# A change to a kernel

A Trainium2 kernel in raw Bass. Each change is traced through the code before it is run; then its result is given, and at the end why.

## The inputs

From the reference program:

~~~python
D_MODEL = 1024
BATCH = 1
SEQ = 512
DEPTH = 2
DEC_BATCH = 8
DEC_SEQ = 1
PAST_LEN = 256
PAGE_SIZE = 128
N_PAGES = PAST_LEN // PAGE_SIZE
HEAD_DIM = 64
W_A = D_MODEL // 2
W_B = D_MODEL - W_A
H_A = W_A // HEAD_DIM
H_B = W_B // HEAD_DIM
H_IDX = 4
D_IDX = 64
TOPK_MAX = 256
D_FF = 4 * D_MODEL
ROPE_THETA = 10000.0
EPS = 1e-6
Q_BLOCK = 128
RET_CHUNK = 128
COL_SIZES = (W_A, W_A, W_A, H_IDX * D_IDX, D_IDX, H_IDX, W_B, W_B, W_B, W_B)
N_IN = sum(COL_SIZES)
kernel_name = "hymba_dsa_retention_decoder_step"
F32 = jnp.float32
_drawn_inputs = setup_inputs
def setup_inputs(seed: int = 0) -> dict:
    key = jax.random.key(seed)
    ks = jax.random.split(key, 20)
    used = DEC_BATCH * N_PAGES
    n_pool = used + max(1, used // 4)
    nrm = jax.random.normal
    def gain(k, shape):
        return 1.0 + 0.05 * nrm(k, shape, F32)
    page_table = jax.random.permutation(ks[0], n_pool)[:used].reshape(DEC_BATCH, N_PAGES).astype(jnp.int32)
    return {
        "x_prompt": nrm(ks[1], (BATCH, SEQ, D_MODEL), F32),
        "x_sample": nrm(ks[2], (DEC_BATCH, DEC_SEQ, D_MODEL), F32),
        "cache_k": nrm(ks[3], (DEPTH, n_pool, PAGE_SIZE, H_A, HEAD_DIM), F32),
        "cache_v": nrm(ks[4], (DEPTH, n_pool, PAGE_SIZE, H_A, HEAD_DIM), F32),
        "cache_kidx": nrm(ks[5], (DEPTH, n_pool, PAGE_SIZE, D_IDX), F32),
        "state_ret": nrm(ks[6], (DEPTH, DEC_BATCH, H_B, HEAD_DIM, HEAD_DIM), F32),
        "page_table": page_table,
        "w_in": nrm(ks[7], (DEPTH, D_MODEL, N_IN), F32) * D_MODEL ** -0.5,
        "w_out": nrm(ks[8], (DEPTH, D_MODEL, D_MODEL), F32) * D_MODEL ** -0.5,
        "g_ret": gain(ks[9], (DEPTH, W_B)),
        "g_mix_pre": gain(ks[10], (DEPTH, D_MODEL)),
        "g_mix_post": gain(ks[11], (DEPTH, D_MODEL)),
        "g_ffn_pre": gain(ks[12], (DEPTH, D_MODEL)),
        "g_ffn_post": gain(ks[13], (DEPTH, D_MODEL)),
        "w_up": nrm(ks[14], (DEPTH, D_MODEL, D_FF), F32) * D_MODEL ** -0.5,
        "w_down": nrm(ks[15], (DEPTH, D_FF, D_MODEL), F32) * D_FF ** -0.5,
    }
def setup_inputs(seed=0):
    import zlib
    import numpy as np
    out = dict(_drawn_inputs(seed))
    spreads = {}
    factors = {}
    for name, (base, spread) in spreads.items():
        noise = np.random.default_rng([zlib.crc32(name.encode()), seed]).standard_normal(out[name].shape)
        drawn = base * np.exp(spread * noise) if base else spread * noise
        out[name] = __import__('jax').numpy.asarray(drawn.astype(out[name].dtype))
    for name, factor in factors.items():
        out[name] = (out[name] * factor).astype(out[name].dtype)
    return out
~~~

## The kernel

This version passes the check below. Parts that the changes do not touch are left out, as marked.

~~~python
import numpy as np
import concourse.bass as bass
from concourse import mybir
from contextlib import ExitStack
F32 = mybir.dt.float32
I32 = mybir.dt.int32
ALU = mybir.AluOpType
ACT = mybir.ActivationFunctionType
AX_X = mybir.AxisListType.X
D = 1024
DEPTH = 2
SEQ = 512
NB = 8
PAGE = 128
NPAGES = 2
PAST = PAGE * NPAGES
L = PAST + 1
HD = 64
NH = 8
NI = 4
# ... lines 21 to 24 left out
HALVES = (slice(0, SEQ // 2), slice(SEQ // 2, TOK))
# ... lines 26 to 30 left out
W = 512
W_IDX = NI * HD + HD + NI
# ... lines 33 to 35 left out
SLOTS = 4
# ... lines 37 to 42 left out
BLOCKED = (4, 5, 6)
# ... lines 44 to 62 left out
def parts_of(c):
    return len(BLOCKS) if c in BLOCKED else TILES
def done_base(c):
    return sum(parts_of(m) for m in range(c))
def read_base(c):
    return sum(1 if m in BLOCKED else TILES for m in range(c))
# ... lines 69 to 73 left out
def block_cost(c, i):
    if c in BLOCKED:
        return 8 if BLOCKS[i] else 4
    return 16 if tile_order(c)[i] < NT else 4
def head_steps(c, i):
# ... lines 79 to 81 left out
    n = ATT_BLOCKS.index((c, i))
# ... lines 83 to 122 left out
def product_number(q, n):
    return PRODUCTS.index((q, n)) + 1
def product_last(q):
    return max(product_number(q, n) for n in ROLES)
def sum_number(q, n):
    return SUMS.index((q, n)) + 1
def bank_before(q, n):
    found, bank = None, BANKS[q][ROLES[n]]
    for a, b in PRODUCTS[0:PRODUCTS.index((q, n))]:
        if BANKS[a][ROLES[b]] == bank:
            found = a, ROLES[b]
    return None if found == (q, ROLES[n]) else found
def opens(n):
    return n in (1, 4, 5, 6)
def unit_of(q):
    kind, half, i = STAGES[q]
    u = U_FFN + 2 * half * U_UP
    return [u + i] if kind == "up" else [u + U_UP + 2 * i, u + U_UP + 2 * i + 1]
def quad(q, which):
    kind, half, i = STAGES[q]
    return {"11": (2 * i, 0), "12": (2 * i, 1), "21": (2 * i + 1, 0), "22": (2 * i + 1, 1)}[which]
def adds_up(q):
    return STAGES[q][0:2] == ("down", 1)
def down_ready(q, which):
    p = STAGES[q][2]
    if p < 2:
        return 4 * p + ("11", "22", "21", "12").index(which) + 1
    return 9 + ("11", "21", "22", "12").index(which) // 2 * 4 + {"11": 2 * p - 4, "21": 2 * p - 3, "22": p - 2, "12": p}[which]
PER_LAYER = dict(
# ... lines 152 to 158 stand in the diff
    ssc_read=1, sbias_ready=1, smx_ready=2, sp_ready=2, om_ready=2, att_read=32, p_ready=32, gate_ready=5,
    kbd_ready=4, attm_ready=8, sbd_ready=4, qtd_ready=3, o_read=5, gvar_ready=5, b_ready=5, sret_ready=1, sopart=1,
    rstd_ready=6, x_ready=32, hn_ready=16, ht_ready=16, u2_ready=24, u3_ready=24, c22_ready=24, c21_ready=24,
    c12_ready=24, ft_ready=64, c11_dve=4, dn_ready=16, knew_done=8, gain_ready=5, osq_ready=5,
    pads_ready=2, sq_used=54, s_ready=96, kidx_in=256, gains_in=32, state_in=16, out_ki=32, out_k=32, out_v=32,
    out_r=48, bounce=64, bounce_o=16, w_slot0=208, w_slot1=208, w_slot2=224, w_slot3=224, c_slot0=128, c_slot1=128,
    c_slot2=128, c_slot3=128)
def item_bank(n):
    return n % 2
def square_first(norm, h, k):
    return [s for s in SQUARES if s[0:2] == (norm, h)][0] == (norm, h, k)
def square_direct(norm, h, k):
    return (norm, h) == (4, 1) and k in (4, 6)
def squares_of(layer):
    return [s for s in SQUARES if s[0] < 5 or layer < DEPTH - 1]
def square_number(layer, norm, h, k):
    order = squares_of(layer)
    n = order.index((norm, h, k)) + 1
    return n, sum(1 for s in order[0:n] if not square_first(*s) and not square_direct(*s))
def counter():
    n = {}
    def up(sem):
        n[sem.num] = n.get(sem.num, 0) + 1
        return n[sem.num]
    return n, up
def build(nc, x, w_idx, w_all, gains, g_first, g_ret, cache_k, cache_v, cache_ki, state, pages, tab_cos, tab_sin,
# ... lines 185 to 187 left out
    with ctx:
# ... lines 189 to 193 left out
        wring = [sb(f"wring{i}", [P, UNIT]) for i in range(SLOTS)]
        BIG = 4 * TILES * W + 3 * 4 * SEQ
        FFT, SUM_AT, SUM_SET = (KD + FT) * TOK, BIG + 2368, 1024
        arena = sb("arena", [P, BIG + CSLOTS * 4 * L + 3 * W + 256 + 384 + 512])
# ... lines 198 to 244 left out
        cs1, cs2 = quarter(kbd_flat, 0), quarter(kbd_flat, 2 * W)
# ... lines 246 to 288 left out
        def sem(name):
            s = ctx.enter_context(nc.semaphore(name))
            if name in PER_LAYER:
                per_layer[s.num] = PER_LAYER[name]
            return s
# ... lines 294 to 305 left out
        last_upd = sem("last_upd")
        y_mm = sem("y_mm")
        y_read = sem("y_read")
        sq_ready = sem("sq_ready")
        sq_used = sem("sq_used")
        stat_mm = sem("stat_mm")
        std_ready = sem("std_ready")
        rstd_ready = sem("rstd_ready")
        tok_mm = sem("tok_mm")
        tok_std = sem("tok_std")
        rtok_ready = sem("rtok_ready")
        h_ready = sem("h_ready")
        proj_done = sem("proj_done")
        proj_read = sem("proj_read")
        proj_p1 = sem("proj_p1")
        proj_c11 = sem("proj_c11")
        proj_p5 = sem("proj_p5")
        proj_u2 = sem("proj_u2")
        proj_u3 = sem("proj_u3")
        proj_c22 = sem("proj_c22")
        proj_c12 = sem("proj_c12")
        proj_c21 = sem("proj_c21")
        proj_scaled = sem("proj_scaled")
        in_sums = sem("in_sums")
        chunk_sums = sem("chunk_sums")
        rope_done = sem("rope_done")
        tr_mm = sem("tr_mm")
        tr_read = sem("tr_read")
        ts_mm = sem("ts_mm")
        ts_read = sem("ts_read")
        dot_mm = sem("dot_mm")
        dot_read = sem("dot_read")
        comb_done = sem("comb_done")
        sdot_mm = sem("sdot_mm")
        srelu_done = sem("srelu_done")
        wx_ready = sem("wx_ready")
        wm_mm = sem("wm_mm")
        wm_ready = sem("wm_ready")
        ssc_mm = sem("ssc_mm")
        ssc_read = sem("ssc_read")
        sbias_ready = sem("sbias_ready")
        bias_ready = sem("bias_ready")
        knew_done = sem("knew_done")
        cache_used = sem("cache_used")
        smx_ready = sem("smx_ready")
        sp_exp = sem("sp_exp")
        sp_ready = sem("sp_ready")
        spt_mm = sem("spt_mm")
# ... lines 354 to 367 left out
        sig_ready = sem("sig_ready")
# ... lines 369 to 416 left out
        w_slot = [sem(f"w_slot{i}") for i in range(SLOTS)]
# ... lines 418 to 430 left out
        def block_read(c, i):
            if c in BLOCKED and BLOCKS[i]:
                taken = {1: proj_p1, 2: proj_c11, 6: proj_u2, 5: proj_p5, 7: proj_u3, 3: proj_c12, 4: proj_c21}[BLOCKS[i]]
                return taken, BLOCKED.index(c) + 1
            return proj_read, read_base(c) + (1 if c in BLOCKED else i + 1)
# ... lines 436 to 442 left out
        def chunk_block(c, which):
            a, b = int(which[0]) - 1, int(which[1]) - 1
            v = wring[(2 * c + b) % SLOTS][:].rearrange("p (k n) -> p k n", n=W)
            return v[:, :, a * 2 * P:(a + 1) * 2 * P]
        def tokens_of(c):
            return {4: zr[1], 5: zr[0], 6: gate}[c]
        def quad_of(c, which):
            a, b = int(which[0]) - 1, int(which[1]) - 1
            return tokens_of(c)[:, 2 * b:2 * b + 2, a * 2 * P:(a + 1) * 2 * P]
        def product_bank(c, n):
            return ps[:, bank_of(c, BLOCKS.index(n)), 0:W].rearrange("p (t n) -> p t n", t=2)
        def product_at(c, n):
            return done_base(c) + BLOCKS.index(n) + 1
        def past(s):
            return now[0] * per_layer.get(s.num, 0)
        def unit_used(u):
            if u < U_PROJ:
                return proj_done, done_base(u // 2 + 1)
# ... lines 461 to 476 left out
        def early_block(q, which):
            v = wring[(U_PROJ + U_OUT + q // 2) % SLOTS][:].rearrange("p (i b j n) -> p i b j n", i=2, b=2, n=P)
            return v[:, q % 2, int(which[1]) - 1]
        def block_at(q, which):
            units = unit_of(q)
            a, b = int(which[0]) - 1, int(which[1]) - 1
            if len(units) == 1:
                v = wring[units[0] % SLOTS][:].rearrange("p (a b j n) -> p a b j n", a=2, b=2, n=P)
                return v[:, a, b]
            return wring[units[a] % SLOTS][:].rearrange("p (j b n) -> p b j n", b=2, n=P)[:, b]
        @block.sync
        def _(sp):
# ... lines 489 to 497 left out
            for l in range(DEPTH):
# ... lines 499 to 501 left out
                def unit(u):
                    if u >= SLOTS:
                        sm, v = unit_used(u - SLOTS)
                        sp.wait_ge(sm, past(sm) + v)
                    elif l:
                        sp.wait_ge(st_mm, past(st_mm) - PER_LAYER["st_mm"] + unit_used(UNITS - SLOTS + u)[1])
                    if U_PROJ + U_OUT <= u < U_FFN:
                        first = U_PROJ + U_OUT + 2 * (u - U_PROJ - U_OUT) - 2
                        src = w_all[l:l + 1, first:first + 2, :, 0:UNIT // 2].rearrange("a b p n -> p (a b) n")
                        dst = wring[u % SLOTS][:].rearrange("p (i n) -> p i n", i=2)
                    else:
                        at = u - 2 if u < U_FFN else u - 2 - U_HALF
                        src, dst = w_all[l:l + 1, at:at + 1].rearrange("a b p n -> (a b p) n"), wring[u % SLOTS][:]
                    sp.dma_start(dst, src).then_inc(w_slot[u % SLOTS], 16)
                def cache_tile(i):
# ... lines 517 to 519 left out
                    for j in range(NPAGES):
                        pid = page[b * NPAGES + j]
                        if i < NB:
                            src = cache_k[l:l + 1, bass.ds(pid, 1)].rearrange("a b (h p) k -> p (a b h) k", p=P)
                            dst = c[:].rearrange("p (h k) -> p h k", k=L)[:, :, j * PAGE:(j + 1) * PAGE]
                        else:
                            src = cache_v[l:l + 1, bass.ds(pid, 1)].rearrange("a b k n -> (a b k) n")
                            dst = c[:, j * W:(j + 1) * W]
                        sp.dma_start(dst, src).then_inc(c_slot[i % CSLOTS], 16)
                if l:
                    for u in range(2):
                        sp.wait_ge(st_mm, past(st_mm) - PER_LAYER["st_mm"] + unit_used(UNITS - SLOTS + u)[1])
# ... lines 532 to 577 left out
        def _(pe):
            mm = nc.tensor.matmul
            counts, up = counter()
            def unit_here(u):
                if u < 2 and now[0]:
                    pe.wait_ge(next_w[u], 16 * now[0])
                if u >= 2:
                    pe.wait_ge(w_slot[u % SLOTS], past(w_slot[u % SLOTS]) + 16 * (u // SLOTS + (u % SLOTS >= 2)))
# ... lines 586 to 607 left out
            def first_chunk():
                for k in range(KD):
# ... lines 610 to 613 left out
                    for t in range(NT):
                        last = mm(ps[:, bank_of(0, t), 0:W_IDX], h_feat[:, k, token_cols(t)], wt, start=(k == 0), stop=(k == KD - 1))
                        if k == KD - 1:
                            last.then_inc(proj_done, 1)
# ... lines 618 to 621 left out
            def sample_tile(c, i, k):
                wt = wring[(2 * c + k // 4) % SLOTS]
# ... lines 624 to 628 left out
            def project(c, between):
                width = W if c else W_IDX
                for i, t in enumerate(tile_order(c)):
                    if c == 0 and now[0] == 0 and t < NT:
                        continue
                    if i == 0:
                        unit_here(2 * c)
                    if bank_taken(c, i):
                        taken, value = bank_taken(c, i)
                        pe.wait_ge(taken, past(taken) + value)
                    for k in range(KD):
                        if i == 0 and k == 4:
                            unit_here(2 * c + 1)
                        if c == 0 and now[0] and t in (0, SEQ // 2 // P):
                            pe.wait_ge(h_ready, past(h_ready) - 2 * KD + (KD if t else 0) + k + 1)
                        if t < NT:
                            wt = wring[(2 * c + k // 4) % SLOTS][:, (k % 4) * width:(k % 4 + 1) * width]
                            last = mm(ps[:, bank_of(c, i), 0:width], h_feat[:, k, token_cols(t)], wt,
                                      start=(k == 0), stop=(k == KD - 1))
                        else:
                            last = sample_tile(c, i, k)
                        if k < KD - 1:
                            between(i, k)
                    last.then_inc(proj_done, 1)
                    between(i, KD - 1)
            def project_blocks(c, between):
                q = BLOCKED.index(c)
                for i, n in enumerate(BLOCKS):
                    if i < 2:
                        unit_here(2 * c + i)
# ... lines 659 to 673 stand in the diff
                        t, j = divmod(k, 4)
                        low, high = slice(t * P, (t + 1) * P), slice((t + 2) * P, (t + 3) * P)
                        if n == 0:
                            last = sample_tile(c, i, k)
                        else:
                            a = {1: chunk_block(c, "11"), 2: chunk_block(c, "12"), 3: chunk_block(c, "12"),
                                 4: chunk_block(c, "22"), 5: cs1, 6: cs2, 7: chunk_block(c, "21")}[n][:, j, :]
                            b = {1: h_feat[:, j, low], 2: h_feat[:, 4 + j, low], 3: h_feat[:, 4 + j, high], 4: in4[:, j, low],
                                 5: (last_in1 if c == 6 else in1)[:, j, low], 6: in2[:, j, low], 7: in3[:, j, low]}[n]
                            last = mm(product_bank(c, n)[:, t, :], b, a, start=(opens(n) and k == 0), stop=(j == 3),
                                      skip_group_check=True)
                        if k < KD - 1:
                            between(i, k)
                    last.then_inc(proj_done, 1)
                    between(i, KD - 1)
            def transpose_group(z, c0, c1):
                g = counts.get(tr_mm.num, 0) - past(tr_mm)
                if g >= 2:
                    pe.wait_ge(tr_read, past(tr_read) + g - 1)
                for t in range(NT):
                    last = nc.tensor.transpose(ps[0:c1 - c0, 4 + g % 2, t * P:(t + 1) * P], z[:, t, c0:c1], idn[:])
                last.then_inc(tr_mm, 1)
# ... lines 696 to 712 left out
            def beside_q(i, k):
# ... lines 714 to 721 left out
                if 1 <= i <= 3 and k % 4 == 1:
                    j = 4 * (i - 1) + k // 2
                    b, h = 1 + j // NI, j % NI
                    if j == 0:
                        pe.wait_ge(tr_read, past(tr_read) + 3)
                    else:
                        pe.wait_ge(dot_read, past(dot_read) + j)
# ... lines 729 to 732 left out
                if (i, k) == (3, KD - 1):
                    pe.wait_ge(kidx_in, past(kidx_in) + 16 * NB * NPAGES)
                    pe.wait_ge(ts_read, past(ts_read) + 1)
# ... lines 736 to 739 left out
            def beside_k(i, k):
# ... lines 741 to 745 left out
                if (i, k) == (0, KD - 1):
                    pe.wait_ge(wm_ready, past(wm_ready) + 1)
                    pe.wait_ge(srelu_done, past(srelu_done) + 1)
# ... lines 749 to 751 left out
                if (i, k) == (1, KD - 1):
                    pe.wait_ge(rope_done, past(rope_done) + 2 * TILES)
                    pe.wait_ge(dot_read, past(dot_read) + 3 * NI)
# ... lines 755 to 759 left out
            def beside_v(i, k):
                if (i, k) == (1, KD - 1):
                    pe.wait_ge(rope_done, past(rope_done) + 3 * TILES)
                    pe.wait_ge(ts_read, past(ts_read) + 2)
# ... lines 764 to 785 left out
            def attend(i):
# ... lines 787 to 801 left out
                if i < NT * NH and i % 2 == 0:
                    b, h = divmod(i, NH)
                    if i == 0:
                        pe.wait_ge(tr_read, past(tr_read) + 11)
# ... lines 806 to 825 left out
            def beside_qb(i, k):
                if (i, k) == (0, 3):
                    sample_scores(1)
                if (i, k) == (1, 5):
                    pe.wait_ge(ssc_read, past(ssc_read) + 1)
                    pe.wait_ge(ts_read, past(ts_read) + 3)
# ... lines 832 to 910 left out
            def beside_vb(i, k):
# ... lines 912 to 918 left out
                if (i, k) == (1, 5):
                    pe.wait_ge(tr_read, past(tr_read) + 19)
# ... lines 921 to 930 left out
            def item(n):
# ... lines 932 to 935 left out
                for k in range(KD):
                    last = mm(ps[:, item_bank(n), 0:span(h)], wring[u % SLOTS][:, (m % 2 * KD + k) * P:(m % 2 * KD + k + 1) * P],
# ... lines 938 to 1050 left out
        def _(act):
# ... lines 1052 to 1068 left out
            for dst, src in loads:
                act.dma_start(dst, src).then_inc(const_in, 16)
            act.wait_ge(zeroed, 1)
            act.wait_ge(first_h, KD)
            def square(norm, h, k, src):
                number, added = square_number(now[0], norm, h, k)
                if square_first(norm, h, k):
                    if norm > 2:
                        act.wait_ge(stat_mm, past(stat_mm) + {(3, 0): 1, (3, 1): 3, (4, 0): 2, (4, 1): 4, (5, 0): 5, (5, 1): 6}[norm, h])
                    dst = ssum[:, HALVES[h]]
                elif square_direct(norm, h, k):
                    dst = direct_square(k)
                else:
                    if added >= 3:
                        act.wait_ge(sq_used, past(sq_used) + added - 2)
                    dst = sqr[added % 2][:, 0:span(h)]
                nc.scalar.activation(dst, src, ACT.Square).then_inc(sq_ready, 1)
# ... lines 1086 to 1113 left out
            def evacuate(c, i):
                t = NT if c in BLOCKED else tile_order(c)[i]
# ... lines 1116 to 1118 left out
                act.wait_ge(proj_done, past(proj_done) + done_base(c) + i + 1)
                if c in (3, 7):
                    dst, sc = v_tok[0:r, t, :], 0
                elif c in BLOCKED:
                    dst, sc = tokens_of(c)[0:r, t, :], (1 if c == 5 else 0)
                else:
# ... lines 1125 to 1127 left out
                    dst, sc = raw[m % 3][0:r, 0:(W if c else W_IDX - NI)], 0
                pieces = sample_cols(c) if t == NT else [(0, W if c else W_IDX)]
                for g, (c0, c1) in enumerate(pieces):
# ... lines 1131 to 1137 left out
                    nc.scalar.activation(dst[:, c0:c1], ps[rr, bank_of(c, i), 0:c1 - c0], ACT.Copy,
                                         scale=rtok[rr, sc, t:t + 1]).then_inc(done, 1)
                    act.wait_ge(done, up(done))
            def gate_sigmoid(n):
# ... lines 1142 to 1144 left out
                act.wait_ge(proj_done, past(proj_done) + product_at(6, 7))
                nc.scalar.activation(e, gate[0:r, t, :], ACT.Sigmoid).then_inc(sig_ready, 1)
                act.wait_ge(sig_ready, up(sig_ready))
            def take_p1(c):
                if c == 5:
                    act.wait_ge(out_k, past(out_k) + 32)
                act.wait_ge(proj_done, past(proj_done) + product_at(c, 1))
                nc.scalar.activation(quad_of(c, "21"), product_bank(c, 1), ACT.Copy).then_inc(proj_p1, 1)
                act.wait_ge(proj_p1, up(proj_p1))
            def take_p5(c):
                act.wait_ge(proj_done, past(proj_done) + product_at(c, 5))
                nc.scalar.activation(quad_of(c, "22"), product_bank(c, 5), ACT.Copy).then_inc(proj_p5, 1)
                act.wait_ge(proj_p5, up(proj_p5))
            def scaled(c, which, src, done):
                a, b = int(which[0]) - 1, int(which[1]) - 1
                for e in range(2):
                    t = 2 * b + e
                    sm = done if e else act_step
                    nc.scalar.activation(quad_of(c, which)[:, e, :], src[:, e, :], ACT.Copy,
                                         scale=rtok[:, 1 if c == 5 else 0, t:t + 1]).then_inc(sm, 1)
                    act.wait_ge(sm, up(sm))
            def take_first(c):
                act.wait_ge(proj_done, past(proj_done) + product_at(c, 2))
                scaled(c, "11", product_bank(c, 2), proj_c11)
            def scale_quad(c, which, summed):
                act.wait_ge(summed, past(summed) + BLOCKED.index(c) + 1)
                scaled(c, which, quad_of(c, which), proj_scaled)
# ... lines 1172 to 1180 left out
            def beside(c, i, s):
# ... lines 1182 to 1185 left out
                if (c, i, s) == (5, 1, 0):
# ... lines 1187 to 1189 left out
                    scale_quad(4, "21", proj_c21)
# ... lines 1191 to 1194 left out
                if (c, i, s) == (6, 0, 1):
                    scale_quad(5, "21", proj_c21)
# ... lines 1197 to 1202 left out
            def take_groups(dsts):
                for d in dsts:
                    act.wait_ge(tr_mm, counts.get(tr_read.num, 0) + 1)
                    src = ps[:, 4 + (counts.get(tr_read.num, 0) - past(tr_read)) % 2, :]
                    if d is kdup:
# ... lines 1208 to 1210 left out
                        nc.scalar.activation(kdup[HD:P], keys, ACT.Copy).then_inc(tr_read, 1)
                        act.wait_ge(tr_read, up(tr_read))
                    else:
                        nc.scalar.activation(d, src, ACT.Copy).then_inc(tr_read, 1)
                        act.wait_ge(tr_read, up(tr_read))
# ... lines 1216 to 1275 left out
            def relu_square(q, which, summed, done):
                m, h = quad(q, which)
# ... lines 1278 to 1283 left out
            def final_square(q, which):
                m, h = quad(q, which)
                act.wait_ge(dn_ready, past(dn_ready) + down_ready(q, which))
                square(4, h, m, osb[:, m, HALVES[h]])
            for l in range(DEPTH):
# ... lines 1289 to 1301 left out
                nc.scalar.activation(kit[:, :, PAST], ps[0:HD, 7, NI * NB:(NI + 1) * NB], ACT.Copy).then_inc(ts_read, 1)
                act.wait_ge(ts_read, up(ts_read))
                act.dma_start(ki_out[bass.ds(l, 1)].rearrange("a (t p) n -> p (a t) n", p=P), zr[0][:, 0:NT, NI * HD:(NI + 1) * HD]).then_inc(out_ki, 16)
                act.dma_start(kis_out[bass.ds(l, 1)].rearrange("a p n -> (a p) n"), zr[0][0:NB, NT, NI * HD:(NI + 1) * HD]).then_inc(out_ki, 16)
                for j in range(3 * NI):
# ... lines 1307 to 1310 left out
                    nc.scalar.activation(s_sb[j % 2][:, 0:(b + 1) * P], ps[:, 4 + j % 2, 0:(b + 1) * P], ACT.Relu).then_inc(dot_read, 1)
                    act.wait_ge(dot_read, up(dot_read))
# ... lines 1313 to 1315 left out
                nc.scalar.activation(rs[:], ps[:, 2:4, 0:L], ACT.Relu).then_inc(srelu_done, 1)
                act.wait_ge(srelu_done, up(srelu_done))
# ... lines 1318 to 1328 left out
                nc.scalar.activation(qs[HD:P, :, 1:104:34], q_s[HD:P], ACT.Copy).then_inc(ts_read, 1)
                act.wait_ge(ts_read, up(ts_read))
# ... lines 1331 to 1336 left out
                nc.scalar.activation(kTs[:], ps[:, 7, 0:4 * NB].rearrange("p (h b) -> p h b", b=NB), ACT.Copy).then_inc(ts_read, 1)
                act.wait_ge(ts_read, up(ts_read))
# ... lines 1339 to 1368 left out
                scale_quad(6, "21", proj_c21)
# ... lines 1370 to 1517 left out
        def _(dve):
# ... lines 1519 to 1521 left out
            for k in range(1, KD):
# ... lines 1523 to 1525 left out
                v.tensor_tensor(ssum[:], ssum[:], (pt_sbw[1][:, 0:TOK], p_sbw[1])[k % 2][:], ALU.add).then_inc(first_sum, 1)
# ... lines 1527 to 1535 left out
            def inverse(h, dst):
                dve.wait_ge(std_ready, counts.get(rstd_ready.num, 0) + 1)
                v.reciprocal(dst[:, HALVES[h]], std[:, HALVES[h]]).then_inc(rstd_ready, 1)
                dve.wait_ge(rstd_ready, up(rstd_ready))
            def rope(c, i):
                nh = NH if c else NI + 1
                t, r = i, rows(i)
                if c in BLOCKED:
                    if t < NT:
                        dve.wait_ge(proj_scaled, past(proj_scaled) + 3 * BLOCKED.index(c) + (3 if t < 2 else 2))
# ... lines 1546 to 1564 left out
                v.tensor_tensor(zt, zt, rope_tmp[0:r, 0:nh * HD], ALU.add).then_inc(rope_done, 1)
                dve.wait_ge(rope_done, up(rope_done))
            def chunk_u2(c):
                dve.wait_ge(proj_p1, past(proj_p1) + BLOCKED.index(c) + 1)
                dve.wait_ge(proj_done, past(proj_done) + product_at(c, 6))
                v.tensor_tensor(quad_of(c, "12"), product_bank(c, 6), quad_of(c, "21"), ALU.add).then_inc(proj_u2, 1)
                dve.wait_ge(proj_u2, up(proj_u2))
            def chunk_u3(c):
                dve.wait_ge(proj_done, past(proj_done) + product_at(c, 7))
                v.tensor_tensor(quad_of(c, "21"), product_bank(c, 7), quad_of(c, "21"), ALU.add).then_inc(proj_u3, 1)
                dve.wait_ge(proj_u3, up(proj_u3))
            def chunk_c22(c):
                dve.wait_ge(proj_p5, past(proj_p5) + BLOCKED.index(c) + 1)
                v.tensor_tensor(quad_of(c, "22"), quad_of(c, "22"), quad_of(c, "21"), ALU.add).then_inc(proj_c22, 1)
                dve.wait_ge(proj_c22, up(proj_c22))
            def chunk_c12(c):
                dve.wait_ge(proj_done, past(proj_done) + product_at(c, 3))
                v.tensor_tensor(quad_of(c, "12"), product_bank(c, 3), quad_of(c, "12"), ALU.add).then_inc(proj_c12, 1)
                dve.wait_ge(proj_c12, up(proj_c12))
            def chunk_c21(c):
                dve.wait_ge(proj_done, past(proj_done) + product_at(c, 4))
                v.tensor_tensor(quad_of(c, "21"), quad_of(c, "21"), product_bank(c, 4), ALU.subtract).then_inc(proj_c21, 1)
                dve.wait_ge(proj_c21, up(proj_c21))
            def combine(j):
                b, h = 1 + j // NI, j % NI
                dve.wait_ge(dot_read, past(dot_read) + j + 1)
# ... lines 1591 to 1594 left out
                else:
                    v.scalar_tensor_tensor(sc[b], r, wi[:, b, h:h + 1], sc[b], ALU.mult, ALU.add).then_inc(comb_done, 1)
                    dve.wait_ge(comb_done, up(comb_done))
                if h == NI - 1:
                    v.tensor_tensor(sc[b][:, b * P:(b + 1) * P], sc[b][:, b * P:(b + 1) * P], causal_bias[:], ALU.add).then_inc(dve_step, 1)
# ... lines 1600 to 1609 left out
            def masked_max(i):
# ... lines 1611 to 1615 left out
                v.tensor_tensor_reduce(out=s_sb[c][:, 0:n], in0=ps[:, 4 + c, 0:n], in1=masks[b],
                                       scale=-ATT_SCALE, scalar=3e38, op0=ALU.add, op1=ALU.min,
                                       accum_out=neg_mx[:, c:c + 1]).then_inc(att_read, 1)
                dve.wait_ge(att_read, up(att_read))
            def attend(i):
                if i < NT * NH and i % 2 == 0:
                    masked_max(i)
                    masked_max(i + 1)
                if 1 <= i <= NT * NH:
                    j = i - 1
                    n, c = (j // NH + 1) * P, j % 2
                    dve.wait_ge(p_exp, past(p_exp) + j + 1)
                    v.reciprocal(rinv[:, c:c + 1], rsum[:, j % P_SLOTS:j % P_SLOTS + 1]).then_inc(dve_step, 1)
                    dve.wait_ge(dve_step, up(dve_step))
                    p = p_sb[j % P_SLOTS][:, 0:n]
                    v.tensor_scalar(p, p, rinv[:, c:c + 1], None, ALU.mult).then_inc(p_ready, 1)
                    dve.wait_ge(p_ready, up(p_ready))
            def gate_mult(n):
                t = GATE_ORDER[n]
                r = rows(t)
                dve.wait_ge(sig_ready, past(sig_ready) + n + 1)
                dve.wait_ge(gain_ready, past(gain_ready) + n + 1)
                v.tensor_tensor(gate[0:r, t, :], gate[0:r, t, :], gate_tmp[t][0:r], ALU.mult).then_inc(gate_ready, 1)
                dve.wait_ge(gate_ready, up(gate_ready))
# ... lines 1640 to 1646 stand in the diff
            stv = st[:].rearrange("p (d e) -> p d e", e=HD)
            def sample_state(q):
                d8 = slice(8 * q, 8 * q + 8)
                tv = rt[0][:].rearrange("p (d e) -> p d e", e=HD)
                if q == 0:
                    dve.wait_ge(bounce, past(bounce) + 64)
                    dve.wait_ge(state_in, past(state_in) + 16)
                v.tensor_tensor(tv, kr[:, d8].rearrange("p (d o) -> p d o", o=1).to_broadcast([P, 8, HD]),
                                vr[:].rearrange("p (o e) -> p o e", o=1).to_broadcast([P, 8, HD]), ALU.mult).then_inc(dve_step, 1)
                dve.wait_ge(dve_step, up(dve_step))
                sq = st[:, 512 * q:512 * (q + 1)]
                done = sret_ready if q == 3 else dve_step
                v.scalar_tensor_tensor(sq, sq, gam[:], rt[0][:], ALU.mult, ALU.add).then_inc(done, 1)
                dve.wait_ge(done, up(done))
                v.tensor_tensor(tv, stv[:, d8, :], qr[:, d8].rearrange("p (d o) -> p d o", o=1).to_broadcast([P, 8, HD]), ALU.mult).then_inc(dve_step, 1)
                dve.wait_ge(dve_step, up(dve_step))
                dst = op[:] if q == 0 else rt[1][:, 0:HD]
                v.tensor_reduce(dst, rt[0][:].rearrange("p (d e) -> p e d", e=HD), AX_X, ALU.add).then_inc(dve_step, 1)
                dve.wait_ge(dve_step, up(dve_step))
                if q:
                    done = sopart if q == 3 else dve_step
                    v.tensor_tensor(op[:], op[:], rt[1][:, 0:HD], ALU.add).then_inc(done, 1)
# ... lines 1669 to 1677 left out
            def next_state(c):
# ... lines 1679 to 1681 left out
                for e in range(2):
# ... lines 1683 to 1687 left out
                    else:
# ... lines 1689 to 1691 left out
                        v.tensor_tensor(s_bd[rr, :, cc], s_tmp[rr], su[rr, :, cc], ALU.add).then_inc(done, 1)
# ... lines 1693 to 1697 left out
            def centre(t):
# ... lines 1699 to 1701 left out
                v.tensor_reduce(gn_mu[0:r, t, :], ov, AX_X, ALU.add).then_inc(dve_step, 1)
# ... lines 1703 to 1705 left out
                v.tensor_tensor(oc[0:r, t, :].rearrange("p (h d) -> p h d", d=HD), ov,
                                gn_mu[0:r, t, :].rearrange("p (h o) -> p h o", o=1).to_broadcast([r, NH, HD]), ALU.subtract).then_inc(o_read, 1)
                dve.wait_ge(o_read, up(o_read))
            def variance(t):
                r = rows(t)
                dve.wait_ge(osq_ready, past(osq_ready) + t + 1)
                v.tensor_reduce(gn_var[0:r, t, :], osq[0:r].rearrange("p (h d) -> p h d", d=HD), AX_X, ALU.add).then_inc(gvar_ready, 1)
# ... lines 1713 to 1723 left out
            def update(g, h, k):
# ... lines 1725 to 1730 left out
                v.tensor_tensor(x_feat[:, k, hc], x_feat[:, k, hc], upd[:, hc], ALU.add).then_inc(x_ready, 1)
# ... lines 1732 to 1738 left out
            def hidden_sums(j):
                b11, b12, b22 = h_feat[:, j, lo], h_feat[:, j, hi], h_feat[:, 4 + j, hi]
                v.tensor_tensor(ht3[:, j, :], b22, b12, ALU.subtract).then_inc(ht_ready, 1)
                dve.wait_ge(ht_ready, up(ht_ready))
                v.tensor_tensor(h_feat[:, j, hi_low], h_feat[:, j, hi_low], b11, ALU.subtract).then_inc(ht_ready, 1)
                dve.wait_ge(ht_ready, up(ht_ready))
                v.tensor_tensor(ht2[:, j, :], b22, b12, ALU.subtract).then_inc(ht_ready, 1)
                dve.wait_ge(ht_ready, up(ht_ready))
            def hidden_last(j):
                v.tensor_tensor(ht4[:, j, :], ht2[:, j, 0:SEQ // 2], h_feat[:, 4 + j, lo], ALU.subtract).then_inc(ht_ready, 1)
                dve.wait_ge(ht_ready, up(ht_ready))
            def square_sum(q, n):
# ... lines 1751 to 1753 left out
                if n == 0:
                    dve.wait_ge(f22_ready, past(f22_ready) + a)
                    dve.wait_ge(f12_ready, past(f12_ready) + a)
                    v.tensor_tensor(ft3[:, j, :], b22, b12, ALU.subtract).then_inc(ft_ready, 1)
                elif n == 1:
                    dve.wait_ge(f11_ready, past(f11_ready) + a)
                    v.tensor_tensor(ff[:, 2 * j, hi_low], ff[:, 2 * j, hi_low], b11, ALU.subtract).then_inc(ft_ready, 1)
                elif n == 2:
                    v.tensor_tensor(ft2[:, j, :], b22, b12, ALU.subtract).then_inc(ft_ready, 1)
                else:
                    dve.wait_ge(f21_ready, past(f21_ready) + a)
                    v.tensor_tensor(ft4[:, j, :], ft2[:, j, 0:SEQ // 2], b21, ALU.subtract).then_inc(ft_ready, 1)
# ... lines 1766 to 1769 left out
            def place(q, which):
                m, h = quad(q, which)
                return (ff if STAGES[q][0] == "up" else osb)[:, m, HALVES[h]]
            def second_sum(q):
                dve.wait_ge(st_mm, past(st_mm) + product_number(q, 6))
                dve.wait_ge(p1_ready, past(p1_ready) + q + 1)
                v.tensor_tensor(u2s[q % 2], ps[:, BANKS[q]["Y"], 0:WIDE], p1_at(q), ALU.add).then_inc(u2_ready, 1)
                dve.wait_ge(u2_ready, up(u2_ready))
            def third_sum(q):
                y, p1 = ps[:, BANKS[q]["Y"], 0:WIDE], p1_at(q)
                if adds_up(q):
                    x, bank = place(q, "11"), ps[:, BANKS[q]["X"], 0:SEQ // 2]
                    dve.wait_ge(st_mm, past(st_mm) + product_number(q, 2))
                    v.tensor_tensor(x, x, bank, ALU.add).then_inc(c11_dve, 1)
# ... lines 1784 to 1787 left out
                v.tensor_tensor(u3s[q % 2], y, p1, ALU.add).then_inc(u3_ready, 1)
                dve.wait_ge(u3_ready, up(u3_ready))
                if adds_up(q):
                    for which, u in (("21", u3s[q % 2][:, 0:SEQ // 2]), ("22", u3s[q % 2]), ("12", u2s[q % 2])):
                        o = place(q, which)
                        v.tensor_tensor(o, o, u, ALU.add).then_inc(dve_step, 1)
                        dve.wait_ge(dve_step, up(dve_step))
            def take_c22(q):
                dve.wait_ge(st_mm, past(st_mm) + product_number(q, 5))
                o = place(q, "22")
                v.tensor_tensor(o, o if adds_up(q) else u3s[q % 2], ps[:, BANKS[q]["W"], 0:WIDE], ALU.add).then_inc(c22_ready, 1)
                dve.wait_ge(c22_ready, up(c22_ready))
            def take_c21(q):
                dve.wait_ge(st_mm, past(st_mm) + product_number(q, 4))
                o = place(q, "21")
                v.tensor_tensor(o, o if adds_up(q) else u3s[q % 2][:, 0:SEQ // 2], ps[:, BANKS[q]["Z"], 0:SEQ // 2], ALU.subtract).then_inc(c21_ready, 1)
                dve.wait_ge(c21_ready, up(c21_ready))
            def take_c12(q):
                dve.wait_ge(st_mm, past(st_mm) + product_number(q, 3))
                o = place(q, "12")
                v.tensor_tensor(o, o if adds_up(q) else u2s[q % 2], ps[:, BANKS[q]["W"], 0:WIDE], ALU.add).then_inc(c12_ready, 1)
                dve.wait_ge(c12_ready, up(c12_ready))
            def report(q, which, taken):
# ... lines 1811 to 1817 left out
                v.reciprocal(rtok[:, 0, ts], std_tok[:, ts]).then_inc(dve_step, 1)
                dve.wait_ge(dve_step, up(dve_step))
                v.tensor_scalar(rtok[:, 1, ts], rtok[:, 0, ts], HD ** -0.5, None, ALU.mult).then_inc(dve_step, 1)
                dve.wait_ge(dve_step, up(dve_step))
                v.tensor_scalar(rtok[:, 2, ts], rtok[:, 0, ts], NI ** -0.5 * HD ** -0.5, None, ALU.mult).then_inc(rtok_ready, 1)
                dve.wait_ge(rtok_ready, up(rtok_ready))
            def own_values(g):
                dve.wait_ge(cache_used, past(cache_used) + NB + 4 * g + 4)
                dve.wait_ge(vrep_ready, past(vrep_ready) + g + 1)
                v.scalar_tensor_tensor(vrep[:, g, :], vrep[:, g, :], ps_s[:, g, PAST:L], ps[:, 2 + g, :],
                                       ALU.mult, ALU.add).then_inc(dve_step, 1)
                dve.wait_ge(dve_step, up(dve_step))
                vg = vrep[:, g, :].rearrange("p (h d) -> p h d", d=HD)
                v.tensor_tensor(vg, vg, dg[:].rearrange("p (h o) -> p h o", o=1).to_broadcast([P, NH, HD]), ALU.mult).then_inc(om_ready, 1)
                dve.wait_ge(om_ready, up(om_ready))
            def ahead(c, i):
                if i == 7:
                    chunk_c12(c)
                if i == 0:
                    chunk_c21(c - 1)
                if i == 4:
                    chunk_u2(c)
# ... lines 1840 to 1845 stand in the diff
                if (c, i, s) == (4, 6, 1):
# ... lines 1847 to 1852 stand in the diff
                if (c, i, s) == (6, 6, 0):
                    decayed_keys(2)
                if (c, i, s) == (6, 6, 1):
                    decayed_keys(3)
            sc = masks
            for l in range(DEPTH):
                now[0] = l
                if l == 0:
                    token_scales(0)
                    token_scales(1)
                    dve.wait_ge(tabs_in, 32)
                rope(0, 0)
                rope(0, 1)
                if l:
                    token_scales(1)
                for i in range(2, TILES):
                    rope(0, i)
                if l == 0:
                    dve.wait_ge(const_in, 16 * CONSTS)
                wv = wi[0:NB, NT:TILES, :]
                v.tensor_tensor(wx[:].rearrange("b g (q h) -> b (g q) h", h=32)[:, :, 0:NI],
# ... lines 1874 to 1937 left out
                for c in range(NT):
# ... lines 1939 to 1945 left out
                    if c == 3:
                        dve.wait_ge(bounce_o, past(bounce_o) + 16)
                        v.tensor_tensor(o_s[:].rearrange("b (h e) -> b h e", e=HD), op2[:, :, 0, :], op2[:, :, 1, :], ALU.add).then_inc(dve_step, 1)
# ... lines 1949 to 2029 left out
        def _(pool):
# ... lines 2031 to 2039 left out
            def add_square(norm, h, k):
# ... lines 2041 to 2043 left out
                if not square_first(norm, h, k):
                    hc = HALVES[h]
                    added = square_number(now[0], norm, h, k)[1]
                    nc.gpsimd.tensor_tensor(ssum[:, hc], ssum[:, hc], sqr[added % 2][:, 0:span(h)], ALU.add).then_inc(sq_used, 1)
                    pool.wait_ge(sq_used, up(sq_used))
            def sum_pair(q, n):
                assert past(s_ready) + sum_number(q, n) == counts.get(s_ready.num, 0) + 1
                if n == 1:
                    for u in unit_of(q):
                        pool.wait_ge(w_slot[u % SLOTS], past(w_slot[u % SLOTS]) + 16 * (u // SLOTS + (u % SLOTS >= 2)))
# ... lines 2054 to 2057 left out
                a11, a12, a21, a22 = (block_at(q, which) for which in ("11", "12", "21", "22"))
                s1, s2 = sums_at(q, 1), sums_at(q, 2)
                dst, in0, in1, op = {1: (s1, a21, a22, ALU.add), 2: (s2, s1, a11, ALU.subtract),
                                     3: (a21, a11, a21, ALU.subtract), 4: (a12, a12, s2, ALU.subtract)}[n]
                nc.gpsimd.tensor_tensor(dst, in0, in1, op).then_inc(s_ready, 1)
                pool.wait_ge(s_ready, up(s_ready))
            def input_sum(n):
# ... lines 2065 to 2076 left out
                dst, in0, in1_ = {1: (in1, b12, b11), 2: (in2, b22, in1), 3: (in3, b22, b12), 4: (in4, in2, b21),
                                  5: (last_in1, b12, b11)}[n]
                for e in range(4):
                    nc.gpsimd.tensor_tensor(dst[:, e], in0[:, e], in1_[:, e], ALU.subtract).then_inc(in_sums, 1)
                    pool.wait_ge(in_sums, up(in_sums))
            def chunk_sum(c, n):
                q = BLOCKED.index(c)
                if n == 1:
                    for u in (2 * c, 2 * c + 1):
                        pool.wait_ge(w_slot[u % SLOTS], past(w_slot[u % SLOTS]) + 16 * (u // SLOTS + (u % SLOTS >= 2)))
                    if q:
                        pool.wait_ge(proj_done, past(proj_done) + product_at(BLOCKED[q - 1], 5))
                    else:
                        pool.wait_ge(dot_mm, past(dot_mm) + 3 * NI)
                if n == 3:
                    pool.wait_ge(proj_done, past(proj_done) + product_at(c, 0))
                if n == 4:
                    pool.wait_ge(proj_done, past(proj_done) + product_at(c, 2))
                a11, a12, a21, a22 = (chunk_block(c, which) for which in ("11", "12", "21", "22"))
                dst, in0, in1_, op = {1: (cs1, a21, a22, ALU.add), 2: (cs2, cs1, a11, ALU.subtract),
                                      3: (a21, a11, a21, ALU.subtract), 4: (a12, a12, cs2, ALU.subtract)}[n]
                for e in range(4):
                    nc.gpsimd.tensor_tensor(dst[:, e], in0[:, e], in1_[:, e], op).then_inc(chunk_sums, 1)
                    pool.wait_ge(chunk_sums, up(chunk_sums))
            def weight_sums(q):
                sum_pair(q, 1)
                sum_pair(q, 2)
                sum_pair(q, 3)
            def last_sum(q):
                sum_pair(q, 4)
            for l in range(DEPTH):
                now[0] = l
                pool.wait_ge(ts_read, past(ts_read) + 3)
                for b in range(NB):
                    if b >= CSLOTS:
                        pool.wait_ge(cache_used, past(cache_used) + b - CSLOTS + 1)
                    kc = cring[b % CSLOTS][:].rearrange("p (h k) -> p h k", k=L)
                    nc.gpsimd.tensor_copy(kc[:, :, PAST], kTs[:, :, b]).then_inc(knew_done, 1)
                    pool.wait_ge(knew_done, up(knew_done))
                input_sum(1)
                input_sum(2)
                input_sum(3)
                chunk_sum(4, 1)
                chunk_sum(4, 2)
                input_sum(4)
                chunk_sum(4, 3)
                chunk_sum(4, 4)
# ... lines 2124 to 2131 stand in the diff
                    pool.wait_ge(sig_ready, past(sig_ready) + n + 1)
                    nc.gpsimd.tensor_tensor(gate[0:r, t, :], gate[0:r, t, :], gret[0:r, :], ALU.mult).then_inc(gain_ready, 1)
                    pool.wait_ge(gain_ready, up(gain_ready))
                for c in range(NT):
                    centred_squares(c)
                centred_squares(NT)
                for a in (p1s, p1_more):
                    nc.gpsimd.memset(a[:, :, SEQ // 2:WIDE], 0.0).then_inc(pads_ready, 1)
                    pool.wait_ge(pads_ready, up(pads_ready))
                for norm, h, k in SQUARES:
                    if norm < 4:
                        add_square(norm, h, k)
                weight_sums(0)
                pool.wait_ge(ht_ready, past(ht_ready) + 16)
                last_sum(0)
                for q in range(1, EARLY):
                    weight_sums(q)
                    last_sum(q)
                weight_sums(EARLY)
                for q in range(EARLY, LAST + 1):
                    last_sum(q)
# ... lines 2153 to 2164 left out
                for norm, h, k in order[order.index((4, 1, 5)):]:
# ... lines 2166 to 2253 left out
~~~

## The check

Each version is built for the chip and then run in the instruction-level simulator with its race detector on. The run must end, and the outputs must be finite and agree with the reference within bounds. A version can fail by a data race, a semaphore race, a deadlock, NaN or inf, wrong values, a read of memory that it has not written, or a refusal by the build. The simulator fills memory that was never written with NaN and refuses most reads of bytes that still belong to an earlier tile.

## Change 1, to the kernel above

~~~diff
--- before.py
+++ after.py
@@ -152,7 +152,7 @@
     proj_done=49, tok_mm=2, tr_mm=19, ts_mm=3, dot_mm=12, sdot_mm=1, wm_mm=1, ssc_mm=1, cache_used=16,
     vrep_mm=1, spt_mm=1, att_mm=32, pt_mm=32, pv_mm=32, as_mm=1, ra_mm=8, su_mm=4, o_mm=4, bt_mm=5, mt_done=16,
     stat_mm=6, st_mm=168, tok_std=6, proj_read=28, proj_p1=3, proj_c11=3, proj_p5=3, proj_u2=3, proj_u3=3, proj_c22=3, proj_c12=3,
-    proj_c21=3, proj_scaled=9, in_sums=20, chunk_sums=48, sig_ready=5, tr_read=19, ts_read=3, dot_read=12, srelu_done=1,
+    proj_c21=3, proj_scaled=9, in_sums=20, chunk_sums=36, sig_ready=5, tr_read=19, ts_read=3, dot_read=12, srelu_done=1,
     wm_ready=1, sp_exp=2, vrep_ready=2, spt_ready=1, p_exp=32, pt_ready=32, as_read=1, blk_read=4,
     gstd_ready=5, bt_read=5, sq_ready=64, wo_read=16, std_ready=6, h_ready=32, p1_ready=24, c11_act=20, f11_ready=16,
     f22_ready=16, f21_ready=16, f12_ready=16, rtok_ready=2, rope_done=25, wx_ready=1, comb_done=12, bias_ready=3,
@@ -659,15 +659,15 @@
                     taken, value = bank_taken(c, i)
                     pe.wait_ge(taken, past(taken) + value)
                     if n == 6:
-                        pe.wait_ge(chunk_sums, past(chunk_sums) + 4 * (4 * q + 2))
+                        pe.wait_ge(chunk_sums, past(chunk_sums) + (4 * (4 * q + 2) if c < 6 else 4 * 4 * q + 2))
                         pe.wait_ge(in_sums, past(in_sums) + 4 * 2)
                     if n == 5 and c == 6:
                         pe.wait_ge(in_sums, past(in_sums) + 4 * 5)
                     if n == 7:
-                        pe.wait_ge(chunk_sums, past(chunk_sums) + 4 * (4 * q + 3))
+                        pe.wait_ge(chunk_sums, past(chunk_sums) + (4 * (4 * q + 3) if c < 6 else 4 * 4 * q + 3))
                         pe.wait_ge(in_sums, past(in_sums) + 4 * 3)
                     if n == 3:
-                        pe.wait_ge(chunk_sums, past(chunk_sums) + 4 * (4 * q + 4))
+                        pe.wait_ge(chunk_sums, past(chunk_sums) + (4 * (4 * q + 4) if c < 6 else 4 * 4 * q + 4))
                     if n == 4:
                         pe.wait_ge(in_sums, past(in_sums) + 4 * 4)
                     for k in range(KD):
@@ -1640,7 +1640,6 @@
             def decayed_keys(t):
                 if t == 0:
                     dve.wait_ge(proj_done, past(proj_done) + product_at(6, 5))
-                    dve.wait_ge(chunk_sums, past(chunk_sums) + 4 * 4 * len(BLOCKED))
                 v.tensor_tensor(kbd[:, t, :].rearrange("p (h d) -> p h d", d=HD), zr[0][:, t, :].rearrange("p (h d) -> p h d", d=HD),
                                 kdec[:].rearrange("p (h o) -> p h o", o=1).to_broadcast([P, NH, HD]), ALU.mult).then_inc(kbd_ready, 1)
                 dve.wait_ge(kbd_ready, up(kbd_ready))
@@ -1840,6 +1839,23 @@
                 if c > 4 and i == 6:
                     chunk_u3(c)
                     chunk_c22(c)
+            def weight_sum(n):
+                if n == 1:
+                    for u in (12, 13):
+                        dve.wait_ge(w_slot[u % SLOTS], past(w_slot[u % SLOTS]) + 16 * (u // SLOTS + (u % SLOTS >= 2)))
+                    dve.wait_ge(chunk_sums, past(chunk_sums) + 4 * 4 * 2)
+                    dve.wait_ge(proj_done, past(proj_done) + product_at(5, 5))
+                if n == 3:
+                    dve.wait_ge(proj_done, past(proj_done) + product_at(6, 0))
+                if n == 4:
+                    dve.wait_ge(proj_done, past(proj_done) + product_at(6, 2))
+                a11, a12, a21, a22 = (chunk_block(6, which) for which in ("11", "12", "21", "22"))
+                dst, in0, in1_, op = {1: (cs1, a21, a22, ALU.add), 2: (cs2, cs1, a11, ALU.subtract),
+                                      3: (a21, a11, a21, ALU.subtract), 4: (a12, a12, cs2, ALU.subtract)}[n]
+                v.tensor_tensor(dst, in0, in1_, op).then_inc(chunk_sums, 1)
+                up(chunk_sums)
+                dve.wait_ge(chunk_sums, past(chunk_sums) + 4 * 4 * 2 + n)
+            sums_beside = {(6, 0, 0): 1, (6, 1, 0): 2, (6, 2, 1): 3, (6, 3, 1): 4}
             turns = {(5, 0, 1): (4, 2), (5, 2, 0): (4, 3), (5, 3, 0): (4, 0), (5, 4, 0): (4, 1), (5, 5, 0): (5, NT),
                      (6, 0, 1): (5, 2), (6, 2, 0): (5, 3), (6, 3, 0): (5, 0), (6, 4, 0): (5, 1)}
             def beside(c, i, s):
@@ -1847,6 +1863,8 @@
                     own_values(1)
                 if (c, i, s) in turns:
                     rope(*turns[c, i, s])
+                if (c, i, s) in sums_beside:
+                    weight_sum(sums_beside[c, i, s])
                 if (c, i, s) == (6, 5, 0):
                     decayed_keys(0)
                     decayed_keys(1)
@@ -2124,8 +2142,6 @@
                 for n in range(1, 5):
                     chunk_sum(5, n)
                 input_sum(5)
-                for n in range(1, 5):
-                    chunk_sum(6, n)
                 pool.wait_ge(gains_in, past(gains_in) + 32)
                 for n, t in enumerate(GATE_ORDER):
                     r = rows(t)
~~~

### Trace

1. The hunks, in order.
- `PER_LAYER`: `chunk_sums` goes from 48 to 36.
- PE `project_blocks`: the `chunk_sums` waits for n = 6, 7, 3 get new values at c = 6.
- DVE `decayed_keys`: the wait on `chunk_sums` at 48 is removed; the function writes `kbd`.
- DVE `weight_sum(n)` and `sums_beside` are new. They touch `cs1`, `cs2`, `wring[0]`, `wring[1]`, `w_slot`, `proj_done` and `chunk_sums`.
- DVE `beside`: calls `weight_sum` at (6,0,0), (6,1,0), (6,2,1), (6,3,1).
- Pool: the four `chunk_sum(6, n)` calls are removed, with their waits.

2. Counts. Pool increments `chunk_sums` 4 times per sum, with 4 sums each for c = 4 and 5: 32. DVE adds 4, giving 36, which agrees with `PER_LAYER`. At c = 6, q = 2, `4 * 4 * q + 2` = 34, then 35 and 36. For c = 4 the waits stay 8, 12, 16; for c = 5, 24, 28, 32.
- 33 is `cs1`, 34 is `cs2`, 35 is a21, 36 is a12.
- Product 6 reads `cs2` and waits 34. Product 7 reads "21" and waits 35. Product 3 reads "12" and waits 36.
- In layer 1 `past` = 36, so DVE waits 68, then 69 to 72.
- Pool's own waits use `up(chunk_sums)`: `pool.wait_ge(chunk_sums, up(chunk_sums))`. `counter()` makes a fresh dict, and the PE block calls `counts, up = counter()` for itself.

3. Does Pool's running count survive layer 1? It did before: Pool was the only incrementer, 48 per layer, so `up` equalled the semaphore value.
- Now Pool's `up` ends layer 0 at 32 while the semaphore ends at 36.
- In layer 1, the first add of `chunk_sum(4, 1)` raises the semaphore to 37, and Pool waits for `up` = 33. That value is already met.
- The next three wait for 34, 35, 36, all met by DVE's layer-0 increments.
- From the fifth instruction on, the wait is 37 while that instruction's own increment is 41. Each wait confirms the instruction four places back.

The line creating Pool's counter is among lines 2031 to 2039, left out. Is the counter shared with DVE, so that `up(chunk_sums)` in `weight_sum` fills the gap? The blocks are written one after another. A shared dict would then hold DVE's 8 calls before Pool starts, or none if Pool were traced first. No order gives 37 at Pool's 33rd call. The assert in `sum_pair` also shows Pool's `counts` running across layers without a reset. The lag of four stands.

4. What does the lag expose? Number Pool's layer-1 `chunk_sums` instructions j = 1 to 32. After j, Pool knows that j − 4 has finished.
- c = 4: sum 1 is j = 1..4 and writes `cs1[:, e]` at j = e + 1. Sum 2 is j = 5..8 and reads `cs1[:, e]` at j = e + 5.
- Before j = 5, the last wait was 36, taken after j = 4. That covers none of layer 1. So j = 5 reads `cs1[:, 0]`, written by j = 1, with no completed wait on j = 1.
- Before j = 6 the wait is 37, which covers j = 1, but j = 6 reads `cs1[:, 1]` from j = 2. Every read is one short.
- No other wait stands between `chunk_sum(4, 1)` and `chunk_sum(4, 2)`: n = 2 has no wait of its own and the two calls are adjacent.

Does queue order close it? The Trainium skill, "GPSIMD Engine Reference", states that completion gates only what waits on the instruction's semaphore, and that each core starts the next instruction once its share is done. It names stale data for partitions a different core wrote. Here each core reads its own 16 partitions, so the values may be right, but no semaphore edge joins the write to the read. This read-after-write on `cs1` is unordered by any wait on every schedule of layer 1.

5. The same waits as a semaphore question. Pool's waits at 33 to 36 in layer 1 are nominally met by DVE's layer-0 increments. Could Pool's own increments meet them instead? That needs Pool's j = 1 to precede DVE's 33 to 36.
- Pool's layer 1 opens with `pool.wait_ge(ts_read, past(ts_read) + 3)`.
- Those ACT copies follow PE work of layer 1, which follows the PE wait at 36 in layer 0.
- So DVE's increments precede Pool's, and each value has one source.

The waits are stale, not ambiguous. In layer 0, `dve.wait_ge(chunk_sums, past + 32)` puts all Pool increments before DVE's 33.

6. Later Pool sums in layer 1.
- Sum 3 (j = 9..12) overwrites a21, which sum 1 read. `input_sum(4)` lies between, with exact `in_sums` waits on later Pool instructions.
- `chunk_sum(5, 2)` repeats the `cs1` pattern of step 4.
- `chunk_sum(5, 4)` at j = 29 reads `cs2[:, 0]` from j = 21. The wait after j = 28 covers j = 24, which closes it.
- PE's waits use `past` = 36 and stay exact.

7. The new DVE sums.
- All operands are SBUF views of the same shape on 128 partitions, legal for `tensor_tensor`.
- Units 12 and 13 give slots 0 and 1, value 16 × 3 = 48, the formula PE's `unit_here` applies.
- The overwrite of `cs1` waits `product_at(5, 5)`. `cs2` was read by product 6. By `opens`, 6 starts the bank that 7 continues, and `ahead` takes u2 at i = 4, u3 and c22 at 6, c12 at 7. The listing of `BLOCKS` is left out, so the place of 6 against 5 is not shown.
- Sum 3 waits on product 0, the sample tile that reads the raw weights. Sum 4 waits on product 2, which reads raw "12".
- Each sum is followed by an exact wait, 33 to 36.

8. Deadlock? Sum 3 sits at i = 2 and needs product 0; sum 4 sits at i = 3 and needs product 2. PE needs 34 at product 6, which `chunk_u2` takes at i = 4, and 35 and 36 later. All four sums come before i = 4 on DVE. The DVE loop that calls `beside` is left out; the printed lines show no cycle.

9. Removed waits.
- `decayed_keys(0)` at (6,5,0) overwrites `kbd`, where `cs1` and `cs2` lie. Their last reader on DVE is now `weight_sum(4)`, completed by the wait at 36. Pool's readers are covered by the wait at 32, and PE's by `product_at(6, 5)`.
- Pool loses its waits on `product_at(6, 0)` and `(6, 2)` before the gate multiply. That multiply still waits `sig_ready + n + 1`, and ACT takes the sigmoid after `product_at(6, 7)`. This closes it.

10. Weighing. Layer 0 is consistent. In layer 1 Pool's `up(chunk_sums)` trails the semaphore by 4, so `chunk_sum(4, 2)` reads `cs1` without a wait covering the write in `chunk_sum(4, 1)`. This holds on every schedule. A report on the stale waits as a semaphore race is possible but ranks lower, since step 5 found one source per value. The forecast is a data race on `cs1` in layer 1.

Verdict before the run: it fails with a data race (chance of passing: 10 in 100).

### Result

The version failed with a data race.

~~~text
RaceCondition: Single-core race (core 0)
READ(arena) without proper synchronization with prior op WRITE(arena) which is Pool instruction #248, but this READ is only synchronized with Pool instructions through #247.
Prior Instruction I-14150 :  PL TensorTensor wait:S[dot_mm]>=24 out=[dt.float32@arena_set+14336:[[23184, 128], [1, 256]]] in=[dt.float32@wring0_set+256:[[2048, 128], [1, 256]], dt.float32@wring1_set+256:[[2048, 128], [1, 256]]] op=AluOpType.add  update:S[chunk_sums]++1
Current Instruction I-14158 :  PL TensorTensor wait:S[chunk_sums]>=36 out=[dt.float32@arena_set+15360:[[23184, 128], [1, 256]]] in=[dt.float32@arena_set+14336:[[23184, 128], [1, 256]], dt.float32@wring0_set:[[2048, 128], [1, 256]]] op=AluOpType.subtract  update:S[chunk_sums]++1
~~~

## Trying a fix

Step 4 found this fault. The read of `cs1` at arena offset 14336 waits `chunk_sums` >= 36, which DVE met in layer 0. It therefore does not cover Pool's #248, which wrote `cs1`. Pool's `up` value needs the four DVE increments of each earlier layer.

~~~diff
--- before.py
+++ after.py
@@ -2116,5 +2116,5 @@
                 for e in range(4):
                     nc.gpsimd.tensor_tensor(dst[:, e], in0[:, e], in1_[:, e], op).then_inc(chunk_sums, 1)
-                    pool.wait_ge(chunk_sums, up(chunk_sums))
+                    pool.wait_ge(chunk_sums, up(chunk_sums) + 4 * now[0])
             def weight_sums(q):
                 sum_pair(q, 1)
~~~

In layer 0 the values stay 1 to 32. In layer 1 Pool's count 33 to 64 becomes 37 to 68, exactly each instruction's own increment, and DVE's wait at 68 follows. DVE's layer-0 increments precede Pool's layer 1 through PE's wait at 36 and `ts_read`, so no value has two sources. Semaphore totals are unchanged. The remaining risk is a fault later in layer 1 that the first one hid, but layer 0 uses the same pattern, so this weighs little. Chance of passing: 90 in 100.

The patched version passed the check.

The run confirms that Pool's `chunk_sums` waits hold once raised by `4 * now[0]`; the patched version was not run on a chip. This cures the fault and restores only the order that those waits had before the change. The four sums stay on DVE, so nothing of the change is given up. The one edited line serves every `chunk_sum` call. Its literal 4 must match DVE's increments per layer.

## Why change 1 failed

The deciding rule comes from the message: a Pool read needs a wait or an explicit drain covering the earlier Pool write. Before the change Pool was the sole incrementer, 48 per layer, so its running count was the semaphore's value and the wait before this read was 52, covering the write at 49.

The Trainium skill, "GPSIMD Engine Reference", names stale reads where a different Q7 core wrote the partitions. The write and the read cover the same 128 partitions, so chip harm is not settled (not run).

The trace in hindsight. Step 3 and step 4 decide the case and hold.

Step 3 depended on the left-out line creating Pool's counter. The printed wait of 36 = 32 + 4 agrees with a count of Pool's own, and the run of the patched version bears it out.

Steps 7 to 9 rested partly on the left-out `BLOCKS` and the DVE loop. The patched version keeps those waits and placements, and its pass closes them in the simulator only. Step 9 omitted Pool's lost `w_slot` and `product_at(5, 5)` waits. The "values may be right" of step 4 stays not run.

To carry over. When work moves to another engine and that engine increments a semaphore on which the first engine waits by its own running count, recompute every one of those waits that comes after a foreign increment, here those of the second layer: they trail by the foreign increments made so far. Compare that lag with the distance from each access to the next one that must follow it, be it a read of written bytes or an overwrite.
